# A change to a kernel

A Trainium2 kernel in raw Bass. Each change is traced through the code before it is run; then its result is given, and at the end why.

## The inputs

From the reference program:

~~~python
D_MODEL = 1024
BATCH = 1
SEQ = 512
DEPTH = 2
HEAD_DIM = 64
ROPE_THETA = 10000.0
RMS_EPS = 1e-6
Q_BLOCK = 128
NEG_INF = -1e30
FORCE = 1e30
POOL_WINDOWS = (2, 4, 8, 16)
POOL_GROUPS = len(POOL_WINDOWS)
POOL_GROUP_DIM = D_MODEL // 16
POOL_DIM = POOL_GROUPS * POOL_GROUP_DIM
POOL_MAXW = max(POOL_WINDOWS)
NSA_HEADS = D_MODEL // 128
NSA_KV_GROUPS = 2
NSA_HPG = NSA_HEADS // NSA_KV_GROUPS
NSA_DIM = NSA_HEADS * HEAD_DIM
NSA_KV_DIM = NSA_KV_GROUPS * HEAD_DIM
CMP_BLOCK = 32
CMP_STRIDE = 16
CMP_HIDDEN = 256
SEL_BLOCK = 64
SEL_COUNT = 16
WINDOW = 512
MOBA_HEADS = 4
MOBA_DIM = MOBA_HEADS * HEAD_DIM
MOBA_BLOCK = 256
MOBA_TOPK = 3
D_FF = ((8 * D_MODEL + 3 * 256 - 1) // (3 * 256)) * 256
IN_SIZES = (POOL_DIM, NSA_DIM, 6 * NSA_KV_DIM, 3 * NSA_HEADS, 3 * MOBA_DIM, 3 * D_MODEL)
IN_COLS = sum(IN_SIZES)
kernel_name = "hybrid_pool_nsa_moba_block"
_drawn_inputs = setup_inputs
def setup_inputs(seed: int = 0) -> dict:
    key = jax.random.key(seed)
    ks = jax.random.split(key, 20)
    f32 = jnp.float32
    def nrm(k, shape, s):
        return jax.random.normal(k, shape, f32) * s
    return {
        "x": nrm(ks[0], (BATCH, SEQ, D_MODEL), 1.0),
        "attn_norm": 1.0 + nrm(ks[1], (DEPTH, D_MODEL), 0.05),
        "w_in": nrm(ks[2], (DEPTH, D_MODEL, IN_COLS), D_MODEL ** -0.5),
        "b_in": nrm(ks[3], (DEPTH, IN_COLS), 0.02),
        "pool_w": nrm(ks[4], (DEPTH, POOL_GROUPS, POOL_GROUP_DIM, POOL_GROUP_DIM), POOL_GROUP_DIM ** -0.5),
        "pool_scale": 1.0 + nrm(ks[5], (DEPTH, POOL_DIM), 0.05),
        "cmp_pos": nrm(ks[6], (DEPTH, 2, CMP_BLOCK, HEAD_DIM), 0.1),
        "cmp_w1": nrm(ks[7], (DEPTH, 2, CMP_BLOCK * HEAD_DIM, CMP_HIDDEN), (CMP_BLOCK * HEAD_DIM) ** -0.5),
        "cmp_b1": nrm(ks[8], (DEPTH, 2, CMP_HIDDEN), 0.02),
        "cmp_w2": nrm(ks[9], (DEPTH, 2, CMP_HIDDEN, HEAD_DIM), CMP_HIDDEN ** -0.5),
        "cmp_b2": nrm(ks[10], (DEPTH, 2, HEAD_DIM), 0.02),
        "w_br_pool": nrm(ks[11], (DEPTH, POOL_DIM, D_MODEL), POOL_DIM ** -0.5),
        "w_br_nsa": nrm(ks[12], (DEPTH, NSA_DIM, D_MODEL), NSA_DIM ** -0.5),
        "w_br_moba": nrm(ks[13], (DEPTH, MOBA_DIM, D_MODEL), MOBA_DIM ** -0.5),
        "w_out": nrm(ks[14], (DEPTH, D_MODEL, D_MODEL), D_MODEL ** -0.5),
        "ffn_norm": 1.0 + nrm(ks[15], (DEPTH, D_MODEL), 0.05),
        "w_gate": nrm(ks[16], (DEPTH, D_MODEL, D_FF), D_MODEL ** -0.5),
        "w_up": nrm(ks[17], (DEPTH, D_MODEL, D_FF), D_MODEL ** -0.5),
        "w_down": nrm(ks[18], (DEPTH, D_FF, D_MODEL), D_FF ** -0.5),
        "final_norm": 1.0 + nrm(ks[19], (D_MODEL,), 0.05),
    }
def setup_inputs(seed=0):
    import zlib
    import numpy as np
    out = dict(_drawn_inputs(seed))
    spreads = {}
    factors = {'cmp_pos': 2.688, 'cmp_b1': 8.0, 'cmp_b2': 7.329}
    for name, (base, spread) in spreads.items():
        noise = np.random.default_rng([zlib.crc32(name.encode()), seed]).standard_normal(out[name].shape)
        drawn = base * np.exp(spread * noise) if base else spread * noise
        out[name] = __import__('jax').numpy.asarray(drawn.astype(out[name].dtype))
    for name, factor in factors.items():
        out[name] = (out[name] * factor).astype(out[name].dtype)
    return out
~~~

## The kernel

This version passes the check below. Parts that the changes do not touch are left out, as marked.

~~~python
from contextlib import ExitStack
import concourse.bass as bass
from concourse import mybir
ALU = mybir.AluOpType
ACT = mybir.ActivationFunctionType
AX = mybir.AxisListType
F32 = mybir.dt.float32
F32R = mybir.dt.float32r
BF16 = mybir.dt.bfloat16
ds = bass.ds
P = 128
D = 1024
S = 512
LAYERS = 2
DK = D // P
QT = S // P
HD = 64
FF = 2816
FT = FF // P
EPS = 1e-6
NEG = -1e30
QSCALE = HD ** -0.5
# ... lines 23 to 28 left out
RING = 4
C_F1, C_MIX, C_AT, C_BR, C_OUT, C_GU, C_DN, NCH = 0, 18, 30, 50, 58, 66, 110, 132
MIX = "GkkkkGvGvvvG"
MIX_G = MIX.count("G")
# ... lines 33 to 38 left out
VTILES = [c for c, t in enumerate(F1) if t[1] == "v"]
NG_COL, NG, GT_W = 1536, 24, 32
BG_COL = 2328
# ... lines 42 to 48 stand in the diff
    at = {}
    def place(name, shape, dt, offset):
        at[name] = offset
        return nc.alloc_sbuf_tensor_at(name, shape, dt, offset=base + offset)
    x = place("x", [P, DK, S], F32, 0)
    h_hi = place("h_hi", [P, DK, S], F32R, 16 * KB)
    h_lo = place("h_lo", [P, DK, S], F32R, 32 * KB)
# ... lines 56 to 60 left out
    act_hi = place("act_hi", [P, FT, S], F32R, 80 * KB)
    act_lo = place("act_lo", [P, FT, S], F32R, 124 * KB)
    gates = place("gates", [P, 24, S], F32, 80 * KB)
# ... lines 64 to 69 stand in the diff
    cmp_blo = place("cmp_blo", [P, 2, 16, 2 * NCMP], F32R, 112 * KB)
    cmp_bhi = place("cmp_bhi", [P, 2, 16, 2 * NCMP], F32R, 120 * KB)
# ... lines 72 to 77 left out
    probs = place("probs", [P, 2, S], F32, 156 * KB)
# ... lines 79 to 87 left out
    r_in = place("r_in", [P, 2, S], F32, 168 * KB)
    r_sw = place("r_sw", [P, 2, S], F32, 172 * KB)
# ... lines 90 to 104 left out
    rstd = place("rstd", [P, S], F32, 184 * KB)
    ssq = place("ssq", [P, S], F32, 186 * KB)
    tmp = place("tmp", [P, 2, S], F32, 188 * KB)
    kon = place("kon", [P, NK], F32, 192 * KB)
    o = 192 * KB + 4 * 1576
    vec = place("vec", [P, NV], F32, o); o += 4 * 168
    sw = place("sw", [P, NSW], F32, o); o += 4 * NSW
    ng_hi = place("ng_hi", [P, DK * NG], F32R, o); o += 4 * 192
    ng_lo = place("ng_lo", [P, DK * NG], F32R, o); o += 4 * 192
    k16 = place("k16", [P, 2, P], BF16, o); o += 512
# ... lines 115 to 122 left out
    epsb = place("epsb", [P, 8], F32, o); o += 32
    fn = place("fn", [P, 8], F32, o); o += 32
    o_end = base + o
    ident = kon[:, K_ID:K_ID + P]
    ones = kon[:, K_ONE:K_ONE + P]
    cos = kon[:, K_COS:K_COS + S]
    sin = kon[:, K_SIN:K_SIN + S]
    cm_neg = kon[:, K_CM0:K_CM0 + QT * NC_PAD].rearrange("p (q n) -> p q n", q=QT)
    cm_one = kon[:, K_CM1:K_CM1 + QT * NC_PAD].rearrange("p (q n) -> p q n", q=QT)
    assert o_end <= nc.sbuf_usable_end, o_end - nc.sbuf_usable_end
    with ExitStack() as ctx:
        def sem(name):
# ... lines 135 to 144 stand in the diff
        w_used = sem("w_used")
        x_ready = sem("x_ready")
# ... lines 147 to 152 stand in the diff
        ng_done = sem("ng_done")
        lin_evac = sem("lin_evac")
        y_done = sem("y_done")
        r_swapped = [sem(f"r_swapped{s}") for s in range(2)]
# ... lines 157 to 210 left out
        gu_evac = sem("gu_evac")
# ... lines 212 to 218 left out
        pool_self = sem("pool_self")
        br_part = sem("br_part")
        eps_set = sem("eps_set")
# ... lines 222 to 224 left out
        class Chain:
            def __init__(self, eng, s, l, per_layer):
                self.eng, self.s, self.base, self.k, self.per = eng, s, l * per_layer, 0, per_layer
            def link(self, ins):
                ins.then_inc(self.s, 1)
                self.k += 1
                self.eng.wait_ge(self.s, self.base + self.k)
            def enter(self, i, n, step, first=0):
                self.outer = (self.base, self.k, n, step, first)
                self.base = self.base + i * step
                self.k -= first * step
            def leave(self):
                base, k, n, step, first = self.outer
                assert self.k - k == step - first * step, (self.s, self.k - k)
                self.base, self.k = base, k + n * step
            def end(self):
                assert self.k == self.per, (self.s, self.k)
        def flat_rows(dram, i):
            return dram[ds(i, 1)].rearrange("a p n -> p (a n)")
        def settle(eng):
# ... lines 245 to 261 stand in the diff
                            slot = (first + j) % RING
                            sp.wait_ge(w_used, NCH * l + RING * i + (first + j + 1))
                            sp.dma_start(w_raw[:, slot, :], flat_rows(weights, NCH * l + RING * i + (first + j))
                                         ).then_inc(raw_in[slot], 16)
                def stack_tokens(kv):
                    if kv == 0:
                        sp.wait_ge(roped, 11 * l + 1)
                    else:
                        sp.wait_ge(y_done, NLIN * l + 2)
                        sp.wait_ge(cb_ready, 2 * l + 1)
                    for g in range(2):
                        src = cmp_src[HD * g:HD * g + HD, kv, :]
                        sp.dma_start(cmp_x[0:HD, g, :], src).then_inc(cx_in, 16)
                        sp.dma_start(cmp_x[HD:P, g, 0:S - 1], src[:, 1:S]).then_inc(cx_in, 16)
                def load_one(c, i=None):
                    at_c = NCH * l + c if i is None else NCH * l + RING * i + c
                    sp.wait_ge(w_used, at_c + 1)
                    sp.dma_start(w_raw[:, c % RING, :], flat_rows(weights, at_c)).then_inc(raw_in[c % RING], 16)
                def stage(s, q_src, kv_tile, heads):
                    sp.dma_start(st_q[:, s, :], q_src).then_inc(staged[s], 16)
                    for half, g in enumerate(heads):
                        sp.dma_start(st_k[HD * half:HD * half + HD, s, :],
                                     ks[HD * g:HD * g + HD, kv_tile, :]).then_inc(staged[s], 16)
                        sp.dma_start(st_v[:, s, :, HD * half:HD * half + HD],
                                     vs[:, :, kv_tile, HD * g:HD * g + HD]).then_inc(staged[s], 16)
                def turn(i, q_srcs, kv_tiles, heads):
                    for j in range(RING):
                        load_one(C_AT + RING + j, i)
                        if j % 2:
# ... lines 291 to 297 stand in the diff
                stack_tokens(1)
                loads(20, 4)
                loads(24, 8)
                sp.wait_ge(roped, 11 * l + 11)
                sp.wait_ge(v_ready, 4 * l + 4)
# ... lines 303 to 313 left out
                loads(56, 76)
            for n in range(DK):
                sp.wait_ge(fin_done, n + 1)
                sp.dma_start(out[:, n, :], x[:, n, :]).then_inc(stored, 16)
            sp.wait_ge(stored, 16 * DK)
        @block.tensor
        def _(pe):
            pe.sem_inc(w_used, RING)
            pe.sem_inc(ms_done, 1)
# ... lines 323 to 329 stand in the diff
                return nc.tensor.matmul(dst, top, lo, start=False, stop=last, skip_group_check=skip)
            def column_tile(slot, dst, hi, lo, k0=0, k1=DK, each=None):
                for k in range(k0, k1):
                    if each is not None:
                        each(k)
# ... lines 335 to 343 stand in the diff
                    if n >= 2:
                        pe.wait_ge(v_ready, 4 * l + n - 1)
# ... lines 346 to 349 left out
                for c in range(18):
                    pe.wait_ge(w_ready, NCH * l + c + 1)
                    if c >= 4:
# ... lines 353 to 360 stand in the diff
                pe.wait_ge(lin_evac, NLIN * l + 15)
                for k in range(DK):
                    mm = split_product(bank[2][0:NG, :], ng_hi[:, k * NG:k * NG + NG], ng_lo[:, k * NG:k * NG + NG],
                                       h_hi[:, k, :], h_lo[:, k, :], k == 0, k == DK - 1)
                mm.then_inc(ng_done, 1)
                def hidden_chunk(c, kv, q):
                    pe.wait_ge(w_ready, NCH * l + c + 1)
# ... lines 368 to 374 left out
                    mm.then_inc(w_used, 1)
# ... lines 376 to 383 left out
                for m, kind in enumerate(MIX):
                    c = C_MIX + m
                    if kind == "G":
                        pe.wait_ge(w_ready, NCH * l + c + 1)
# ... lines 388 to 419 left out
                    if m == K_END + 3:
                        pe.wait_ge(kc_ready, l + 1)
                        pe.wait_ge(roped, 11 * l + 11)
                        for qt in range(QT):
                            for h in range(8):
                                half = HD * (h % 2)
# ... lines 426 to 530 left out
                for n in range(DK):
                    pe.wait_ge(w_ready, NCH * l + C_BR + n + 1)
                    if n >= 2:
                        pe.wait_ge(br_mul, 8 * l + n - 1)
                    each = (lambda k: pe.wait_ge(abc_ready, 8 * l + k + 1)) if n == 0 else None
# ... lines 536 to 538 left out
                    column_tile(slot, bank[b + 2][:], abc_hi, abc_lo, 6, 8, each).then_inc(w_used, 1)
                def out_products(n, k0, k1):
# ... lines 541 to 547 left out
                    if k1 == DK:
                        mm.then_inc(w_used, 1)
                for n in range(2):
                    pe.wait_ge(w_ready, NCH * l + C_OUT + n + 1)
                    out_products(n, 0, DK - 1)
                for n in range(2):
                    out_products(n, DK - 1, DK)
                for n in range(2, DK):
# ... lines 556 to 568 stand in the diff
                        mm = split_product(bank[n][:], w_top[:, slot, n * P:n * P + P],
                                           w_rem[:, slot, n * P:n * P + P], hi, lo, first, last)
                        if last and n < DK - 1:
                            mm.then_inc(dn_done, 1)
                    mm.then_inc(w_used, 1)
                def down_static(f):
                    pe.wait_ge(w_ready, NCH * l + C_DN + f + 1)
                    pe.wait_ge(f_ready, FT * l + f + 1)
                    down((C_DN + f) % RING, act_hi[:, f, :], act_lo[:, f, :], f == 0, f == FT - 1)
                down_static(0)
                down_static(1)
                with pe.Fori(0, 4) as i:
                    for j in range(4):
                        pe.wait_ge(w_ready, NCH * l + 4 * i + (C_DN + 2 + j + 1))
                        pe.wait_ge(f_ready, FT * l + 4 * i + (2 + j + 1))
                        down((C_DN + 2 + j) % RING, flat(act_hi[:, ds(4 * i + (2 + j), 1), :]),
# ... lines 585 to 604 stand in the diff
                        act.wait_ge(raw_in[slot], 16 * (NCH // RING) * l + 16 * (c // RING + 1))
                    else:
                        act.wait_ge(raw_in[slot], 16 * (NCH // RING) * l + 16 * i + 16 * (c // RING + 1))
                    nc.scalar.copy(w_top[:, slot, :], w_raw[:, slot, :]).then_inc(w_split_hi, 1)
                def norm_tile(k, norm):
                    act.wait_ge(x_ready, 16 * l + 8 * norm + k + 1)
                    if k >= 2:
                        act.wait_ge(h_ready, 16 * l + 8 * norm + k)
# ... lines 613 to 622 stand in the diff
                    act.wait_ge(cb_ready, 2 * l + kv + 1)
# ... lines 624 to 630 stand in the diff
                    if kind in ("kc", "k", "q"):
                        s = roped_n % 2
                        if roped_n >= 2:
                            act.wait_ge(roped, 11 * l + roped_n - 1)
                        if kind == "q":
                            if idx == 0:
                                act.wait_ge(qb_done, l + 1)
                            nc.scalar.activation(r_in[:, s, :], t_in, ACT.Identity, bias=qb[:, idx:idx + 1],
                                                 scale=QSCALE).then_inc(y_done, 1)
# ... lines 640 to 648 stand in the diff
                        nc.scalar.activation(cmp_src[:, 1, :], t_in, ACT.Identity, bias=bias).then_inc(y_done, 1)
                    elif kind == "v":
                        if idx >= 2:
                            act.wait_ge(vt_done, 4 * l + idx - 1)
                        nc.scalar.activation(vt[:, idx % 2, :], t_in, ACT.Identity, bias=bias).then_inc(y_done, 1)
                    else:
                        if idx == 1:
                            act.wait_ge(d_ready, 2 * l + 1)
                        nc.scalar.activation(pool_u[:, 16:16 + S], t_in, ACT.Identity, bias=bias).then_inc(y_done, 1)
# ... lines 658 to 664 left out
                for m, kind in enumerate(MIX):
                    prep(C_MIX + m + 2)
                    if m in (K_END + 1, V_END + 1):
                        kv = 0 if m == K_END + 1 else 1
                        act.wait_ge(gelu_t, 2 * l + kv + 1)
                        nc.scalar.activation(hid[0:2 * NCMP, 2, :], hid[0:2 * NCMP, 1, :], ACT.Tanh, scale=GELU_B).then_inc(gelu_a, 1)
                    if kind == "G":
                        act.wait_ge(lin_evac, NLIN * l + 19 + gate_n + 1)
                        nc.scalar.activation(gates[:, gate_n, :], tmp[:, (19 + gate_n) % 2, :], ACT.Tanh,
                                             bias=gb[:, gate_n + 1:gate_n + 2], scale=0.5).then_inc(y_done, 1)
# ... lines 675 to 677 left out
                    if m == 3:
                        for t in range(2):
                            act.wait_ge(py_done, 2 * l + 2)
                            nc.scalar.activation(a_out[:, t, :], bank[4 + t][:], ACT.Identity,
                                                 scale=vec[:, V_PS + t:V_PS + t + 1]).then_inc(a_ready, 1)
# ... lines 683 to 689 left out
                for pair in range(4):
                    ins = nc.scalar.copy(o_cmp[:, pair, :], bank[2 + pair][:])
                ins.then_inc(co_ready, 1)
                def exp_tile(i, t):
# ... lines 694 to 696 left out
                    nc.scalar.activation(probs[:, t % 2, 0:n], bank[t % 2][:, 0:n], ACT.Exp,
                                         bias=row_max[:, t % 2:t % 2 + 1],
                                         accum_out=row_sum[:, t // 4 % 4, 0, t % 4:t % 4 + 1]).then_inc(at_exp, 1)
                def turn(i, last):
                    for t in range(16):
# ... lines 702 to 715 left out
                        if t % 4 == 3:
                            act.wait_ge(lin_evac, NLIN * l + RING * i + (19 + MIX_G + j + 1))
                            nc.scalar.activation(flat(gates[:, ds(RING * i + (MIX_G + j), 1), :]),
                                                 tmp[:, (19 + MIX_G + j) % 2, :], ACT.Tanh,
                                                 bias=gb[:, ds(RING * i + (MIX_G + j + 1), 1)], scale=0.5
# ... lines 721 to 729 left out
                def merged_hi(n):
                    act.wait_ge(br_sum, 8 * l + n + 1)
                    nc.scalar.activation(mg_hi[:, n, :], br_m[:, n % 2, :], ACT.Copy, scale=0.5).then_inc(br_hi, 1)
                for n in range(DK):
                    prep(C_BR + n + 2)
                    if n >= 1:
                        merged_hi(n - 1)
                merged_hi(DK - 1)
                for n in range(DK):
# ... lines 739 to 760 stand in the diff
            dve.sem_inc(x_ready, DK)
            dve.sem_inc(h_ready, 1)
            dve.sem_inc(at_cd, 1)
            dve.sem_inc(at_o, 1)
            dve.sem_inc(at_scale, 2)
            dve.sem_inc(gu_evac, 4)
            nc.vector.memset(epsb[:], EPS).then_inc(eps_set, 1)
# ... lines 768 to 776 stand in the diff
                nc.vector.reciprocal(rstd[:], rstd[:]).then_inc(rstd_done, 1)
                dve.wait_ge(rstd_done, count)
# ... lines 779 to 785 stand in the diff
                    nc.vector.tensor_tensor(w_rem[:, slot, :], w_raw[:, slot, :], w_top[:, slot, :], ALU.subtract
                                            ).then_inc(w_ready, 1)
                def norm_tile(k, norm):
# ... lines 789 to 798 stand in the diff
                                        ).then_inc(gb_done, 1)
                dve.wait_ge(ng_w, l + 1)
                nc.vector.tensor_tensor(ng_lo[:], sw[:, W_NG:W_NG + DK * NG], ng_hi[:], ALU.subtract
# ... lines 802 to 811 left out
                def pool_difference(t):
                    dve.wait_ge(pool_sum, 2 * l + t + 1)
                    for half, total in ((0, pool_b), (1, pool_c)):
                        r = slice(HD * half, HD * half + HD)
                        order.link(nc.vector.tensor_tensor(
                            pool_d[r, t, 0:16], total[r, 16:32], kon[r, K_INV + 16 * t:K_INV + 16 * t + 16], ALU.mult))
                        nc.vector.tensor_tensor(pool_d[r, t, 0:16], pool_d[r, t, 0:16], pool_u[r, 16:32],
                                                ALU.subtract)
                        ins = nc.vector.scalar_tensor_tensor(
                            out=pool_d[r, t, 16:S], in0=total[r, 32:16 + S], scalar=kon[r, K_INVW + t:K_INVW + t + 1],
# ... lines 822 to 832 stand in the diff
                        blocks_rest(0)
                store_v(3)
# ... lines 835 to 837 left out
                nc.vector.tensor_tensor(tmp[0:NG, 0, :], bank[2][0:NG, :], rstd[0:NG, :], ALU.mult
                                        ).then_inc(lin_evac, 1)
                def gate_tile(n, i=None):
                    if i is None:
                        c, b = C_MIX + [m for m, kind in enumerate(MIX) if kind == "G"][n], (19 + n) % 4
                        dve.wait_ge(w_used, NCH * l + c + 1 + RING)
                        dve.wait_ge(y_done, NLIN * l + 19 + n - 1)
                    else:
                        j = n - MIX_G
                        b = 6 + j % 2
                        dve.wait_ge(w_used, NCH * l + RING * i + (C_AT + j + 1 + RING))
# ... lines 849 to 851 left out
                def gelu(kv):
                    c = C_MIX + (V_END if kv else K_END)
                    dve.wait_ge(w_used, NCH * l + c + 1 + RING)
# ... lines 855 to 872 left out
                for m, kind in enumerate(MIX):
# ... lines 874 to 902 left out
                    if m == V_END:
                        dve.wait_ge(cs_exp, l + 1)
                        for qt in range(QT):
                            mask = cm_one[:, qt:qt + 1, :].to_broadcast([P, 8, NC_PAD])
                            ins = nc.vector.tensor_tensor(cmp_p[:, qt], cmp_p[:, qt], mask, ALU.mult)
# ... lines 908 to 920 left out
                for g in range(2):
                    for a in range(4):
                        r = slice(32 * a, 32 * a + NCMP)
                        ins = nc.vector.tensor_tensor(vcmp[r, g, HD * (a % 2):HD * (a % 2) + HD],
# ... lines 925 to 932 left out
                def scale_head(i, h):
                    dve.wait_ge(at_pv, 80 * l + 16 * i + (4 * h + 4 + 2))
                    total, inverse, scale = (row_sum[:, h, k, :] for k in range(3))
# ... lines 936 to 939 left out
                    half = HD * (h % 2)
# ... lines 941 to 996 left out
                for n in range(DK):
                    prep(C_BR + n + 2)
                    dve.wait_ge(w_used, NCH * l + C_BR + n + 1 + RING)
                    if n >= 2:
                        dve.wait_ge(br_sum, 8 * l + n - 1)
                    for b in range(3):
                        ins = nc.vector.scalar_tensor_tensor(
                            out=br_t[:, 3 * (n % 2) + b, :], in0=gates[:, 8 * b + n, :], scalar=1.0,
                            in1=bank[3 * (n % 2) + b][:], op0=ALU.add, op1=ALU.mult)
                    ins.then_inc(br_mul, 1)
# ... lines 1007 to 1009 left out
                for n in range(DK):
                    prep(C_OUT + n + 2)
                    dve.wait_ge(w_used, NCH * l + C_OUT + n + 1 + RING)
                    nc.vector.tensor_tensor(x[:, n, :], bank[6 + n % 2][:], x[:, n, :], ALU.add).then_inc(x_ready, 1)
# ... lines 1014 to 1019 stand in the diff
                    nc.vector.tensor_tensor(flat(act_lo[:, ds(2 * i + s, 1), :]), f_a[:, s, :],
# ... lines 1021 to 1036 stand in the diff
                    else:
                        dve.wait_ge(w_used, NCH * l + NCH + RING)
                    nc.vector.tensor_tensor(x[:, n, :], bank[n][:], x[:, n, :], ALU.add).then_inc(x_ready, 1)
                order.end()
            reciprocal_root(2 * LAYERS + 1)
            for n in range(DK):
                nc.vector.scalar_tensor_tensor(out=x[:, n, :], in0=x[:, n, :], scalar=fn[:, n:n + 1], in1=rstd[:],
# ... lines 1044 to 1064 stand in the diff
                        src = cmp_x[:, :, 16 * b:16 * b + 16 * NCMP].rearrange("p g (n r) -> p r g n", r=16)[:, 0:16:2]
                        pos = vec[:, V_POS + 16 * kv + 8 * b:V_POS + 16 * kv + 8 * b + 8]
                        ins = nc.gpsimd.tensor_tensor(
                            cmp_b[:, kv, 8 * b:8 * b + 8, :].rearrange("p j (g n) -> p j g n", g=2), src,
                            pos.unsqueeze(2).unsqueeze(3).to_broadcast([P, 8, 2, NCMP]), ALU.add)
                    ins.then_inc(cb_ready, 1)
                rope_n = 0
                for c in range(18):
                    kind, idx = F1[c][1], F1[c][2]
# ... lines 1074 to 1080 stand in the diff
                        order.link(nc.gpsimd.tensor_tensor(r_m[:, 1, :], r_sw[:, s, :], sin, ALU.mult))
                        nc.gpsimd.tensor_tensor(dst, r_m[:, 0, :], r_m[:, 1, :], ALU.add).then_inc(roped, 1)
                        rope_n += 1
                        if rope_n == len(ROPED):
                            blocks(0)
                    elif kind == "u":
                        if idx == 0:
                            for buf in (pool_u, pool_b, pool_c):
                                ins = nc.gpsimd.memset(buf[:, 0:16], 0.0)
# ... lines 1090 to 1102 left out
                for n in range(DK):
# ... lines 1104 to 1106 left out
                    pool_mul = nc.gpsimd.tensor_tensor(br_m[:, n % 2, :], br_t[:, 3 * (n % 2), :],
                                                       br_t[:, 3 * (n % 2) + 1, :], ALU.add)
                    pool_mul.then_inc(br_part, 1)
# ... lines 1110 to 1116 stand in the diff
                        pool.wait_ge(gu_evac, 44 * l + 4 * i + (2 * s + 2 + 4))
# ... lines 1118 to 1124 stand in the diff
def layout(np, a):
    mixed_gates = [C_MIX + m for m, kind in enumerate(MIX) if kind == "G"]
    hidden_chunks = [C_MIX + m for m, kind in enumerate(MIX) if kind != "G"]
    weights = np.empty((LAYERS * NCH, P, CH), np.float32)
    vectors = np.zeros((LAYERS, P, NV), np.float32)
    small = np.zeros((LAYERS, P, NSW), np.float32)
    hidden_bias = np.zeros((LAYERS, P, 512), np.float32)
    for l in range(LAYERS):
# ... lines 1133 to 1171 left out
def constants(np):
# ... lines 1173 to 1189 left out
    causal = np.where(np.arange(P)[None, :] > np.arange(P)[:, None], NEG, 0.0).astype(np.float32)
    return k, causal
def kernel(**inputs):
# ... lines 1193 to 1196 left out
    weights, vectors, small, hidden_bias = layout(np, a)
    consts, causal = constants(np)
# ... lines 1199 to 1211 left out
~~~

## The check

Each version is built for the chip and then run in the instruction-level simulator with its race detector on. The run must end, and the outputs must be finite and agree with the reference within bounds. A version can fail by a data race, a semaphore race, a deadlock, NaN or inf, wrong values, a read of memory that it has not written, or a refusal by the build. The simulator fills memory that was never written with NaN and refuses most reads of bytes that still belong to an earlier tile. The race detector takes semaphore waits and drains, with what follows from them, as order. Queue order serves between TensorE's matmuls and transposes, except in the row-tile case below; on another engine it does not order a compute instruction's write after an earlier compute instruction's read, whatever the distance. It also counts as data races, when nothing orders them, two engines on one PSUM bank and 32-partition quadrant, reads included; two matmuls from different row tiles of one tiling mode into one bank and quadrant; and two Pool instructions in which different Q7 cores both read or both write the same 16 partitions, the cores being counted from each operand's start partition. A wait on an engine's compute instruction covers its earlier compute instructions. Most reads of SBUF or PSUM bytes last written under another tensor's name are refused, padding included.

## Change 1, to the kernel above

~~~diff
--- before.py
+++ after.py
@@ -42,7 +42,8 @@
 V_AN, V_B1N, V_BNG, V_BG, V_PS, V_FN, V_CB2, V_POS, V_CB2V, NV = 0, 8, 26, 27, 51, 53, 61, 62, 94, 158
 W_NG, W_2K, W_2V, W_PW, NSW = 0, 192, 448, 576, 832
 K_ID, K_ONE, K_COS, K_SIN, K_CM0, K_CM1, K_INV, K_INVW, NK = 0, 128, 256, 768, 1280, 1408, 1536, 1568, 1570
-DVE_LINKS, POOL_LINKS = 58, 34
+POOL_SQ = 6
+DVE_LINKS, POOL_LINKS = 58, 30
 def trunk(nc, xT, weights, vectors, small, hidden_bias, consts, causal, final_norm, out):
     KB = 1024
     base = 16640
@@ -64,6 +65,7 @@
     mg_hi = place("mg_hi", [P, DK, S], F32R, 80 * KB)
     mg_lo = place("mg_lo", [P, DK, S], F32R, 96 * KB)
     sq = place("sq", [P, S], F32, 112 * KB)
+    sq_a = place("sq_a", [P, 2, S], F32, 114 * KB)
     cmp_src = place("cmp_src", [P, 2, S], F32, 104 * KB)
     cmp_x = place("cmp_x", [P, 2, S], F32, 108 * KB)
     cmp_b = place("cmp_b", [P, 2, 16, 2 * NCMP], F32, 112 * KB)
@@ -135,10 +137,13 @@
             return ctx.enter_context(nc.semaphore(name))
         bank = [ctx.enter_context(nc.psum_tensor(f"bank{b}", [P, S], F32)) for b in range(8)]
         const_in = sem("const_in")
+        x_first = sem("x_first")
+        x_rest = sem("x_rest")
         bias_in = sem("bias_in")
         ht_done = sem("ht_done")
         ht_ready = sem("ht_ready")
         small_in = sem("small_in")
+        sw_in = sem("sw_in")
         raw_in = [sem(f"raw_in{s}") for s in range(RING)]
         w_split_hi = sem("w_split_hi")
         w_ready = sem("w_ready")
@@ -147,6 +152,9 @@
         xg_done = sem("xg_done")
         h_ready = sem("h_ready")
         ssq_ready = sem("ssq_ready")
+        sq_act = sem("sq_act")
+        sq_sum = sem("sq_sum")
+        sq_used = sem("sq_used")
         ms_done = sem("ms_done")
         std_done = sem("std_done")
         rstd_done = sem("rstd_done")
@@ -245,17 +253,15 @@
             eng.sem_inc(passed, 1)
         def flat(ap):
             return ap.rearrange("p a s -> p (a s)")
+        def halves(ap):
+            return ap.rearrange("(a b p) s -> a b p s", a=2, b=2)
         block = ctx.enter_context(nc.Block())
         @block.sync
         def _(sp):
-            sp.dma_start(x[:], xT).then_inc(const_in, 16)
-            sp.dma_start(kon[:], consts).then_inc(const_in, 16)
-            sp.dma_start(tmp[:, 0, 0:P], causal).then_inc(const_in, 16)
-            sp.dma_start(fn[:], final_norm).then_inc(const_in, 16)
+            sp.dma_start(x[:, 0:2, :], xT[:, 0:2, :]).then_inc(x_first, 16)
             with sp.Fori(0, LAYERS) as l:
                 sp.wait_ge(h_ready, 16 * l + 1)
                 sp.dma_start(vec[:], flat_rows(vectors, l)).then_inc(small_in, 16)
-                sp.dma_start(sw[:], flat_rows(small, l)).then_inc(small_in, 16)
                 def loads(first, n):
                     with sp.Fori(0, n // RING) as i:
                         for j in range(RING):
@@ -291,7 +297,9 @@
                             s = j // 2
                             sp.wait_ge(at_pv, 80 * l + 16 * i + (8 * s + 8 + 2))
                             stage(s, q_srcs[s], kv_tiles[s], heads)
-                loads(0, 16)
+                loads(0, 4)
+                sp.dma_start(sw[:], flat_rows(small, l)).then_inc(sw_in, 16)
+                loads(4, 12)
                 sp.dma_start(flat(cb1[:]), flat_rows(hidden_bias, l)).then_inc(bias_in, 16)
                 stack_tokens(0)
                 loads(16, 4)
@@ -323,7 +331,7 @@
             pe.sem_inc(at_pv, 2)
             pe.sem_inc(at_t, 2)
             pe.wait_ge(eps_set, 6)
-            pe.wait_ge(const_in, 64)
+            pe.wait_ge(const_in, 48)
             def split_product(dst, top, rem, hi, lo, first, last, skip=False):
                 nc.tensor.matmul(dst, top, hi, start=first, stop=False, skip_group_check=skip)
                 nc.tensor.matmul(dst, rem, hi, start=False, stop=False, skip_group_check=skip)
@@ -335,9 +343,11 @@
                     mm = split_product(dst, w_top[:, slot, k * P:k * P + P], w_rem[:, slot, k * P:k * P + P],
                                        hi[:, k, :], lo[:, k, :], k == k0, k == k1 - 1)
                 return mm
-            def sum_squares(count):
-                pe.wait_ge(ssq_ready, count)
-                nc.tensor.matmul(bank[7][:], ones, ssq[:], start=True, stop=True).then_inc(ms_done, 1)
+            def sum_squares(norm):
+                pe.wait_ge(ssq_ready, POOL_SQ * norm + POOL_SQ)
+                nc.tensor.matmul(bank[7][:], ones, ssq[:], start=True, stop=False)
+                pe.wait_ge(sq_sum, norm + 1)
+                nc.tensor.matmul(bank[7][:], ones, sq_a[:, 0, :], start=False, stop=True).then_inc(ms_done, 1)
             with pe.Fori(0, LAYERS) as l:
                 def turn_v(n):
                     pe.wait_ge(y_done, NLIN * l + VTILES[n] + 1)
@@ -353,8 +363,8 @@
                         pe.wait_ge(lin_evac, NLIN * l + c - 3)
                     each = (lambda k: pe.wait_ge(h_ready, 16 * l + k + 2)) if c == 0 else None
                     column_tile(c % RING, bank[c % 4][:], h_hi, h_lo, each=each).then_inc(w_used, 1)
-                    if c == 0:
-                        sum_squares(16 * l + 8)
+                    if c == 2:
+                        sum_squares(2 * l)
                     if c - 2 in VTILES:
                         turn_v(VTILES.index(c - 2))
                 pe.wait_ge(ng_split, l + 1)
@@ -556,13 +566,17 @@
                     pe.wait_ge(w_ready, NCH * l + C_OUT + n + 1)
                     pe.wait_ge(x_ready, 16 * l + 8 + n - 1)
                     out_products(n, 0, DK)
-                pe.wait_ge(h_ready, 16 * l + 17)
-                sum_squares(16 * l + 16)
-                with pe.Fori(0, FT // 2) as i:
+                def gate_up(i, j, each=None):
+                    pe.wait_ge(w_ready, NCH * l + 4 * i + (C_GU + j + 1))
+                    pe.wait_ge(gu_evac, 44 * l + 4 * i + (j + 1))
+                    column_tile((C_GU + j) % RING, bank[j][:], h_hi, h_lo, each=each).then_inc(w_used, 1)
+                for j in range(4):
+                    gate_up(0, j, (lambda k: pe.wait_ge(h_ready, 16 * l + 8 + k + 2)) if j == 0 else None)
+                    if j == 0:
+                        sum_squares(2 * l + 1)
+                with pe.Fori(1, FT // 2) as i:
                     for j in range(4):
-                        pe.wait_ge(w_ready, NCH * l + 4 * i + (C_GU + j + 1))
-                        pe.wait_ge(gu_evac, 44 * l + 4 * i + (j + 1))
-                        column_tile((C_GU + j) % RING, bank[j][:], h_hi, h_lo).then_inc(w_used, 1)
+                        gate_up(i, j)
                 pe.wait_ge(gu_evac, 44 * l + 48)
                 def down(slot, hi, lo, first, last):
                     for n in range(DK):
@@ -585,20 +599,27 @@
                              flat(act_lo[:, ds(4 * i + (2 + j), 1), :]), False, False)
                 for f in range(18, FT):
                     down_static(f)
-            sum_squares(16 * LAYERS + 8)
+            for k in range(DK):
+                pe.wait_ge(sq_act, 4 * LAYERS + k + 1)
+                ins = nc.tensor.matmul(bank[7][:], ones, sq_a[:, k % 2, :], start=k == 0, stop=k == DK - 1)
+                ins.then_inc(ms_done if k == DK - 1 else sq_used, 1)
         @block.scalar
         def _(act):
             act.sem_inc(at_exp, 2)
             act.sem_inc(at_ca, 1)
-            act.wait_ge(const_in, 64)
+            act.dma_start(probs[:, 0, 0:P], causal).then_inc(const_in, 16)
+            act.dma_start(kon[:], consts).then_inc(const_in, 16)
+            act.dma_start(fn[:], final_norm).then_inc(const_in, 16)
+            act.dma_start(x[:, 2:DK, :], xT[:, 2:DK, :]).then_inc(x_rest, 16)
             act.wait_ge(eps_set, 6)
+            act.wait_ge(x_first, 16)
             def root(count):
                 act.wait_ge(ms_done, count)
                 nc.scalar.activation(rstd[:], bank[7][:], ACT.Sqrt, bias=epsb[:, 0:1], scale=1.0 / D
                                      ).then_inc(std_done, 1)
             with act.Fori(0, LAYERS) as l:
                 act_order = Chain(act, act_chain, l, 16)
-                act.wait_ge(small_in, 32 * l + 32)
+                act.wait_ge(small_in, 16 * l + 16)
                 def prep(c, i=None):
                     slot = c % RING
                     if i is None:
@@ -613,10 +634,21 @@
                     g = vec[:, (V_FN if norm else V_AN) + k:(V_FN if norm else V_AN) + k + 1]
                     act_order.link(nc.scalar.activation(tmp[:, k % 2, :], x[:, k, :], ACT.Identity, scale=g))
                     nc.scalar.copy(h_hi[:, k, :], tmp[:, k % 2, :]).then_inc(xg_done, 1)
+                def squares(norm):
+                    act.wait_ge(ms_done, norm + 1)
+                    for k in range(POOL_SQ, DK):
+                        act.wait_ge(x_ready, 8 * norm + k + 1)
+                        nc.scalar.activation(sq_a[:, k - POOL_SQ, :], x[:, k, :], ACT.Square).then_inc(sq_act, 1)
                 prep(0)
                 for k in range(DK):
+                    if k == 2:
+                        act.wait_ge(x_rest, 16)
                     norm_tile(k, 0)
                 prep(1)
+                squares(2 * l)
+                prep(2)
+                prep(3)
+                act.wait_ge(sw_in, 16 * l + 16)
                 nc.scalar.copy(ng_hi[:], sw[:, W_NG:W_NG + DK * NG]).then_inc(ng_w, 1)
                 root(2 * l + 2)
                 def blocks_hi(kv):
@@ -624,7 +656,8 @@
                     nc.scalar.copy(cmp_bhi[:, kv], cmp_b[:, kv]).then_inc(cb_hi, 1)
                 roped_n = 0
                 for c in range(18):
-                    prep(c + 2)
+                    if 1 <= c < 17:
+                        prep(c + 3)
                     kind, idx = F1[c][1], F1[c][2]
                     t_in, bias = tmp[:, c % 2, :], vec[:, V_B1N + c:V_B1N + c + 1]
                     act.wait_ge(lin_evac, NLIN * l + c + 1)
@@ -640,9 +673,8 @@
                         else:
                             nc.scalar.activation(r_in[:, s, :], t_in, ACT.Identity, bias=bias).then_inc(y_done, 1)
                         act.wait_ge(y_done, NLIN * l + c + 1)
-                        for quarter in range(4):
-                            other = 32 * (quarter ^ 1)
-                            act.dma_start(r_sw[32 * quarter:32 * quarter + 32, s, :], r_in[other:other + 32, s, :]
+                        for half in range(2):
+                            act.dma_start(halves(r_sw[:, s, :])[:, half], halves(r_in[:, s, :])[:, 1 - half]
                                           ).then_inc(r_swapped[s], 16)
                         roped_n += 1
                     elif kind == "vc":
@@ -739,22 +771,33 @@
                     prep(C_OUT + n + 2)
                     norm_tile(n, 1)
                 act_order.end()
+                squares(2 * l + 1)
+                prep(C_GU + 2)
                 root(2 * l + 3)
                 def ffn_hi(i, s):
                     act.wait_ge(fa_ready, FT * l + 2 * i + (s + 1))
                     nc.scalar.copy(flat(act_hi[:, ds(2 * i + s, 1), :]), f_a[:, s, :]).then_inc(fa_hi, 1)
                 with act.Fori(0, FT // 2) as i:
                     for j in range(4):
-                        prep(C_GU + j + 2, i)
+                        prep(C_GU + j + 3, i)
                         if j % 2 == 0:
                             act.wait_ge(gu_evac, 44 * l + 4 * i + (4 + j + 1))
                             nc.scalar.activation(f_s[:, j // 2, :], f_g[:, j // 2, :], ACT.Silu
                                                  ).then_inc(silu_done, 1)
                         else:
                             ffn_hi(i, j // 2)
-                with act.Fori(0, 5) as i:
+                with act.Fori(0, 4) as i:
                     for j in range(4):
-                        prep(C_DN + 2 + j, i)
+                        prep(C_DN + 3 + j, i)
+                for f in range(19, FT):
+                    prep(C_DN + f)
+            for k in range(DK):
+                act.wait_ge(x_ready, 16 * LAYERS + k + 1)
+                if k >= 2:
+                    act.wait_ge(sq_used, k - 1)
+                else:
+                    act.wait_ge(ms_done, 2 * LAYERS + 1)
+                nc.scalar.activation(sq_a[:, k % 2, :], x[:, k, :], ACT.Square).then_inc(sq_act, 1)
             root(2 * LAYERS + 2)
         @block.vector
         def _(dve):
@@ -768,9 +811,9 @@
             nc.vector.memset(kcmp[:], 0.0).then_inc(eps_set, 1)
             nc.vector.memset(vcmp[:], 0.0).then_inc(eps_set, 1)
             nc.vector.memset(gt[:], 1.0).then_inc(eps_set, 1)
-            dve.wait_ge(const_in, 64)
+            dve.wait_ge(const_in, 48)
             nc.vector.tensor_copy(k16[:, 0, :], ident).then_inc(eps_set, 1)
-            nc.vector.tensor_copy(k16[:, 1, :], tmp[:, 0, 0:P]).then_inc(eps_set, 1)
+            nc.vector.tensor_copy(k16[:, 1, :], probs[:, 0, 0:P]).then_inc(eps_set, 1)
             dve.wait_ge(eps_set, 6)
             def reciprocal_root(count):
                 dve.wait_ge(std_done, count)
@@ -779,7 +822,7 @@
                 settle(dve)
             with dve.Fori(0, LAYERS) as l:
                 order = Chain(dve, dve_chain, l, DVE_LINKS)
-                dve.wait_ge(small_in, 32 * l + 32)
+                dve.wait_ge(small_in, 16 * l + 16)
                 def prep(c, i=None):
                     slot = c % RING
                     dve.wait_ge(w_split_hi, NCH * l + (c + 1) if i is None else NCH * l + 4 * i + (c + 1))
@@ -789,10 +832,16 @@
                     dve.wait_ge(xg_done, 16 * l + 8 * norm + k + 1)
                     nc.vector.tensor_tensor(h_lo[:, k, :], tmp[:, k % 2, :], h_hi[:, k, :], ALU.subtract
                                             ).then_inc(h_ready, 1)
+                def squares(norm):
+                    dve.wait_ge(sq_act, 2 * norm + 2)
+                    nc.vector.tensor_tensor(sq_a[:, 0, :], sq_a[:, 0, :], sq_a[:, 1, :], ALU.add).then_inc(sq_sum, 1)
                 prep(0)
                 for k in range(DK):
                     norm_tile(k, 0)
                 prep(1)
+                squares(2 * l)
+                prep(2)
+                prep(3)
                 nc.vector.tensor_scalar(qb[:, 0:6], vec[:, V_B1N + 6:V_B1N + 12], QSCALE, None, ALU.mult
                                         ).then_inc(qb_done, 1)
                 nc.vector.tensor_scalar(gb[:, 0:25], vec[:, V_BNG:V_BNG + 25], 0.5, None, ALU.mult
@@ -822,11 +871,12 @@
                             in1=pool_u[r, 32:16 + S], op0=ALU.mult, op1=ALU.subtract)
                     ins.then_inc(d_ready, 1)
                 for c in range(18):
-                    prep(c + 2)
                     dve.wait_ge(w_used, NCH * l + c + 1 + RING)
                     if c >= 2:
                         dve.wait_ge(y_done, NLIN * l + c - 1)
                     nc.vector.tensor_tensor(tmp[:, c % 2, :], bank[c % 4][:], rstd[:], ALU.mult).then_inc(lin_evac, 1)
+                    if 1 <= c < 17:
+                        prep(c + 3)
                     if c >= 15:
                         store_v(c - 15)
                     if c == 17:
@@ -1014,6 +1064,8 @@
                     if n >= 1:
                         norm_tile(n - 1, 1)
                 norm_tile(DK - 1, 1)
+                squares(2 * l + 1)
+                prep(C_GU + 2)
                 reciprocal_root(2 * l + 2)
                 def ffn_rest(i, s):
                     dve.wait_ge(fa_hi, FT * l + 2 * i + (s + 1))
@@ -1021,16 +1073,18 @@
                                             flat(act_hi[:, ds(2 * i + s, 1), :]), ALU.subtract).then_inc(f_ready, 1)
                 with dve.Fori(0, FT // 2) as i:
                     for j in range(4):
-                        prep(C_GU + j + 2, i)
                         dve.wait_ge(w_used, NCH * l + 4 * i + (C_GU + j + 1 + RING))
                         nc.vector.tensor_tensor((f_u if j % 2 else f_g)[:, j // 2, :], bank[j][:], rstd[:], ALU.mult
                                                 ).then_inc(gu_evac, 1)
+                        prep(C_GU + j + 3, i)
                         if j == 2:
                             ffn_rest(i, 0)
                     ffn_rest(i, 1)
-                with dve.Fori(0, 5) as i:
+                with dve.Fori(0, 4) as i:
                     for j in range(4):
-                        prep(C_DN + 2 + j, i)
+                        prep(C_DN + 3 + j, i)
+                for f in range(19, FT):
+                    prep(C_DN + f)
                 for n in range(DK):
                     if n < DK - 1:
                         dve.wait_ge(dn_done, 7 * l + n + 1)
@@ -1044,21 +1098,23 @@
                                                op0=ALU.mult, op1=ALU.mult).then_inc(fin_done, 1)
         @block.gpsimd
         def _(pool):
-            pool.wait_ge(const_in, 64)
-            def squares(order, readers, xr):
-                pool.wait_ge(ms_done, readers)
+            pool.wait_ge(const_in, 48)
+            pool.wait_ge(x_first, 16)
+            pool.wait_ge(x_rest, 16)
+            def squares(order, norm):
+                pool.wait_ge(ms_done, norm + 1)
                 settle(pool)
                 order.link(nc.gpsimd.memset(ssq[:], 0.0))
-                for k in range(DK):
-                    pool.wait_ge(x_ready, xr + k + 1)
+                for k in range(POOL_SQ):
+                    pool.wait_ge(x_ready, 8 * norm + k + 1)
                     order.link(nc.gpsimd.tensor_tensor(sq[:], x[:, k, :], x[:, k, :], ALU.mult))
                     nc.gpsimd.tensor_tensor(ssq[:], ssq[:], sq[:], ALU.add).then_inc(ssq_ready, 1)
-                    pool.wait_ge(ssq_ready, xr + k + 1)
+                    pool.wait_ge(ssq_ready, POOL_SQ * norm + k + 1)
                     settle(pool)
             with pool.Fori(0, LAYERS) as l:
                 order = Chain(pool, pool_self, l, POOL_LINKS)
-                squares(order, 2 * l + 1, 16 * l)
-                pool.wait_ge(small_in, 32 * l + 32)
+                squares(order, 2 * l)
+                pool.wait_ge(small_in, 16 * l + 16)
                 def blocks(kv):
                     pool.wait_ge(cx_in, 128 * l + 64 * kv + 64)
                     for b in range(2):
@@ -1074,7 +1130,7 @@
                     if kind in ("kc", "k", "q"):
                         s = rope_n % 2
                         dst = {"kc": cmp_src, "k": ks, "q": qs}[kind][:, idx, :]
-                        pool.wait_ge(r_swapped[s], 64 * (6 - s) * l + 64 * (rope_n // 2 + 1))
+                        pool.wait_ge(r_swapped[s], 32 * (6 - s) * l + 32 * (rope_n // 2 + 1))
                         if rope_n:
                             pool.wait_ge(roped, 11 * l + rope_n)
                         nc.gpsimd.tensor_tensor(r_m[:, 0, :], r_in[:, s, :], cos, ALU.mult)
@@ -1110,7 +1166,7 @@
                     pool.wait_ge(br_part, 8 * l + n + 1)
                     nc.gpsimd.tensor_tensor(br_m[:, n % 2, :], br_m[:, n % 2, :], br_t[:, 3 * (n % 2) + 2, :],
                                             ALU.add).then_inc(br_sum, 1)
-                squares(order, 2 * l + 2, 16 * l + 8)
+                squares(order, 2 * l + 1)
                 with pool.Fori(0, FT // 2) as i:
                     for s in range(2):
                         pool.wait_ge(silu_done, FT * l + 2 * i + (s + 1))
@@ -1118,7 +1174,6 @@
                         nc.gpsimd.tensor_tensor(f_a[:, s, :], f_s[:, s, :], f_u[:, s, :], ALU.mult
                                                 ).then_inc(fa_ready, 1)
                 order.end()
-            squares(Chain(pool, pool_self, LAYERS, POOL_LINKS), 2 * LAYERS + 1, 16 * LAYERS)
 def tiles_by_k(w):
     k = w.shape[0] // P
     return w.reshape(k, P, -1).transpose(1, 0, 2).reshape(P, -1)
~~~

### Trace

1. The diff in order, without judgement.
   - Constants: `POOL_SQ = 6`; `POOL_LINKS` goes from 34 to 30.
   - `sq_a` [P,2,S] F32 at 114 KB, 4 KiB.
   - New semaphores `x_first`, `x_rest`, `sw_in`, `sq_act`, `sq_sum`, `sq_used`; helper `halves`.
   - SP loads only x[:,0:2]; `sw` moves behind `loads(0, 4)`.
   - PE: `const_in` 48; `sum_squares(norm)` is two matmuls into bank 7 and moves to c == 2; gate/up trip 0 is peeled; the final sum is eight matmuls into bank 7.
   - ACT: constant loads (causal into `probs`), the rest of x, `squares`, preps moved one chunk ahead, two swap DMAs in place of four, final squares.
   - DVE: `squares`, the same prep shifts, evacuation before prep.
   - Pool: six squares per norm, `r_swapped` counts of 32, final squares removed.

2. Are links and counts consistent? Pool `squares` makes 1 + 6 = 7 links where it made 9. With two calls per layer that is 4 fewer, so 34 - 4 = 30. `ssq_ready` gains 6 per norm and PE waits `POOL_SQ * norm + POOL_SQ`, which gives 6, 12, 18, 24. `ms_done` starts at 1 and norms 0 to 3 bring it to 2, 3, 4, 5. `root(2l+2)` and `root(2l+3)` wait 2, 3, 4, 5, and the final root waits 6, so these agree.

3. Is anything read before it is loaded? ACT waits `x_first` 16 before its loop and `x_rest` 16 at k == 2. Pool waits both. DVE copies causal from `probs` after `const_in` 48, which only the three constant DMAs raise. `sw` is first read by ACT behind `sw_in`, and DVE's `ng_lo` stands behind `ng_w`. Other readers of `sw` are in left-out lines. In layer 1 SP has waited `h_ready` 17, past the printed layer 0 reads of `sw`.

4. Do the shifted preps cover every chunk once? Front: 0, 1, 2, 3, then `prep(c + 3)` for c = 1 to 16, which is 4 to 19. `MIX` starts at 20. FFN: `prep(C_GU + 2)` is 68, trip 0 is 69 to 72, and trip 10 ends at 66 + 6 + 40 = 112. The down loop does 113 to 128, then f = 19 to 21 does 129 to 131. The chunk sets are complete.

5. Can this front order lock up? PE reaches `sum_squares` after chunks 0 to 2, and these are prepared before ACT's `root`. DVE c = 1 evacuates, then prepares 4, whose load waits `w_used` 5, meaning chunk 0 is used. In the FFN, PE stops after j = 0 for `sq_sum`. ACT and DVE reach `squares` after their norm tiles, and Pool needs only `x_ready` and `ms_done`. No cycle appears.

6. What shares bytes with `sq_a`, 114 to 118 KB? `act_hi` tiles 17 and 18 do, as do `gates` 17 and 18 and part of `cmp_b`. In layer 1 the first square waits `x_ready` 23. The count is 8 initial, 8 from layer 0's out phase, then down adds, so 23 is down add n = 6. That add waits `dn_done`, raised in f = 21, and PE read tiles 17 and 18 before it. For norm 2l+1, `x_ready` 16l+15 lies after DVE's gate reads. Pool's later `cmp_b` write follows `ms_done`, root, `lin_evac`, `y_done` and `r_swapped`. Reuse by the next norm waits `ms_done`, which follows both PE's read and, through `sq_sum`, DVE's.

7. Is bank 7 free for the in-loop sums? At c == 2, PE has waited `h_ready` up to 16l+9 in chunk 0, and DVE raises those after all of its down adds. For norm 2l+1, `gate_up(0, 0)` waits `h_ready` up to 16l+17, which follows the out-phase read of bank 7 at n = 7. Both in-loop uses are ordered.

8. Is bank 7 free for the final sum? The old call waited `ssq_ready` 40, hence all squares and all `x_ready`. The new lines are:
   `pe.wait_ge(sq_act, 4 * LAYERS + k + 1)` and `nc.tensor.matmul(bank[7][:], ones, sq_a[:, k % 2, :], start=k == 0, ...)`.
   At k = 0 PE waits `sq_act` 9. Four norms gave 8, so the ninth is ACT's final square k = 0. It waits `x_ready` 33 and `ms_done` 5. `x_ready` is 8 + 16 + 8 = 32 after layer 1's out phase, so 33 is down add n = 0 only.

9. Who still reads bank 7 then? Layer 1's down product leaves output tile 7 there, and DVE reads it in `nc.vector.tensor_tensor(x[:, n, :], bank[n][:], x[:, n, :], ALU.add)` at n = 7, seven adds after the one that gave 33. No wait holds PE's k = 0 matmul until that add. Its `start=True` write therefore has no order with DVE's read of bank 7, in every quadrant. Only k = 7 waits for the increment of add 7 (`x_ready` 40 before `sq_act` 16), after seven writes. The Trainium skill's PSUM page makes TensorE writing against VectorE reading one bank and quadrant a collision. If the write comes first, x tile 7 is also wrong.

10. Could the layer's end order it indirectly? `w_used`, `dn_done` and `h_ready` add nothing after the loop, because the norm tiles that protected bank 7 in step 7 have no counterpart here. ACT's squares follow DVE add by add, not as a whole. The conflict stands.

11. The swap DMA: `halves(...)[:, half]` gives [a=2, p=32, S], with a whole-partition step in the second dim. The Trainium skill's DMA page warns that such an SBUF side builds and runs but mis-addresses, taking partitions from dim 0 only. Whether the builder or simulator follows this is not shown. Counts are right: 32 per tile, six tiles for s = 0 and five for s = 1. This is a second, serious risk, which could surface as a refusal, stray bytes or wrong values.

12. Weighing: the swap pattern comes earlier in time but depends on how the tools treat the pattern. The bank 7 overwrite follows from printed lines on every schedule, since no chain orders PE's k = 0 write with DVE's n = 7 read. The forecast is a data race on PSUM bank 7 between the final sum of squares and the last down add.

Verdict before the run: it fails with a data race (chance of passing: 4 in 100).

### Result

The version was refused by the build.

~~~text
AssertionError: Cannot rearrange SBTensorHandle or PSumTensorHandle across different partitions
  line 1263, in kernel: trunk(nc, *args, out)
  line 606, in trunk: @block.scalar
  line 677, in _: act.dma_start(halves(r_sw[:, s, :])[:, half], halves(r_in[:, s, :])[:, 1 - half]
  line 257, in halves: return ap.rearrange("(a b p) s -> a b p s", a=2, b=2)
~~~

## Trying a fix

Step 11 found the refused pattern: line 257 splits partitions in `halves`, called for `r_sw` at line 677. Contiguous 32-partition DMAs need four issues and counts of 64. Steps 8 to 10 found the hidden race; `bank[0]`, free once `x_ready` is 33, keeps the overlap.

~~~diff
--- before.py
+++ after.py
@@ -254,6 +254,4 @@
         def flat(ap):
             return ap.rearrange("p a s -> p (a s)")
-        def halves(ap):
-            return ap.rearrange("(a b p) s -> a b p s", a=2, b=2)
         block = ctx.enter_context(nc.Block())
         @block.sync
@@ -602,5 +600,5 @@
             for k in range(DK):
                 pe.wait_ge(sq_act, 4 * LAYERS + k + 1)
-                ins = nc.tensor.matmul(bank[7][:], ones, sq_a[:, k % 2, :], start=k == 0, stop=k == DK - 1)
+                ins = nc.tensor.matmul(bank[0][:], ones, sq_a[:, k % 2, :], start=k == 0, stop=k == DK - 1)
                 ins.then_inc(ms_done if k == DK - 1 else sq_used, 1)
         @block.scalar
@@ -614,7 +612,7 @@
             act.wait_ge(eps_set, 6)
             act.wait_ge(x_first, 16)
-            def root(count):
+            def root(count, b=7):
                 act.wait_ge(ms_done, count)
-                nc.scalar.activation(rstd[:], bank[7][:], ACT.Sqrt, bias=epsb[:, 0:1], scale=1.0 / D
+                nc.scalar.activation(rstd[:], bank[b][:], ACT.Sqrt, bias=epsb[:, 0:1], scale=1.0 / D
                                      ).then_inc(std_done, 1)
             with act.Fori(0, LAYERS) as l:
@@ -674,6 +672,7 @@
                             nc.scalar.activation(r_in[:, s, :], t_in, ACT.Identity, bias=bias).then_inc(y_done, 1)
                         act.wait_ge(y_done, NLIN * l + c + 1)
-                        for half in range(2):
-                            act.dma_start(halves(r_sw[:, s, :])[:, half], halves(r_in[:, s, :])[:, 1 - half]
+                        for quarter in range(4):
+                            other = 32 * (quarter ^ 1)
+                            act.dma_start(r_sw[32 * quarter:32 * quarter + 32, s, :], r_in[other:other + 32, s, :]
                                           ).then_inc(r_swapped[s], 16)
                         roped_n += 1
@@ -799,5 +798,5 @@
                     act.wait_ge(ms_done, 2 * LAYERS + 1)
                 nc.scalar.activation(sq_a[:, k % 2, :], x[:, k, :], ACT.Square).then_inc(sq_act, 1)
-            root(2 * LAYERS + 2)
+            root(2 * LAYERS + 2, 0)
         @block.vector
         def _(dve):
@@ -1131,5 +1130,5 @@
                         s = rope_n % 2
                         dst = {"kc": cmp_src, "k": ks, "q": qs}[kind][:, idx, :]
-                        pool.wait_ge(r_swapped[s], 32 * (6 - s) * l + 32 * (rope_n // 2 + 1))
+                        pool.wait_ge(r_swapped[s], 64 * (6 - s) * l + 64 * (rope_n // 2 + 1))
                         if rope_n:
                             pool.wait_ge(roped, 11 * l + rope_n)
~~~

Each swap DMA now names 32 contiguous partitions, and four of them raise `r_swapped[s]` by the 64 that Pool counts. The first final matmul follows add 0 through `x_ready` 33 and `sq_act` 9, so `bank[0]` has no pending reader, and add 7 keeps `bank[7]`. The final root reads `bank[0]` after `ms_done` 6. No space is added. The remaining risk is an ordering fault in left-out readers of `sw`, `probs` or the bytes of `sq_a`. Chance of passing: 77 in 100.

The patched version passed the check.

The run confirms that the patched version builds and passes the check; it was not run on a chip. The patch cures both faults. It gives up two swap DMAs per tile, going back to four and counts of 64, but keeps the overlap of the final sum with the down adds. No run had the `bank[7]` race alone, so the move to `bank[0]` rests on the printed waits, not on a result. It adds no wait.

## Why change 1 failed

The deciding rule comes from the message: in raw Bass this builder refuses a `rearrange` that splits the partition dimension of an SBUF or PSUM tensor (`SBTensorHandle` or `PSumTensorHandle` in the message). Before the change the swap took plain slices of 32 partitions, so the rule was never met. The DMA page's warning has another reason, that later dims step inside one partition's row, and a form that it says "Builds and runs"; for this `rearrange` the builder stops first.

For the final sum the rule is that a TensorE write and a VectorE read of one bank and quadrant need an order. Before the change, Pool's squares had to finish, behind every down add, before PE wrote `bank[7]`.

On a chip. The build refuses this version, so no program exists and nothing reaches a chip.

The trace in hindsight. Step 11 stood on the faulty line but left "Whether the builder or simulator follows this is not shown". Step 12 then ranked it second because it "depends on how the tools treat the pattern", and the verdict forecast a data race instead; that was the false step. The printed `rearrange` calls on SBUF views outside `halves` keep `p` whole, and that contrast was there to see. A refusal by the build also comes before any race between engines.

Step 6 also left `cmp_blo`, placed at 112 KB like `cmp_b`, out of its list of what shares bytes with `sq_a`. Some users of those bytes stand in left-out lines, so for them only the passing run speaks.

The bank 7 finding of steps 8 to 10 recounts correctly. No run tested it alone: the failing version was never simulated, and the patched version had already moved the sum to `bank[0]`.

To carry over. When a change to a kernel in raw Bass introduces a `rearrange` on an SBUF or PSUM view (`SBTensorHandle` or `PSumTensorHandle` in the message), check whether it splits the partition dimension; this builder refuses that, and a refusal outranks any race found in the same version.
